# A change to a kernel

A Trainium2 kernel in Tile. Each change is traced through the code before it is run; then its result is given, and at the end why.

## The inputs

From the reference program:

~~~python
D_MODEL = 1024
BATCH = 1
SEQ = 512
DEPTH = 1
CHUNK = 64
N_META = 16
QBLK = 128
SB_HEADS = 8
SB_HEAD_DIM = D_MODEL // SB_HEADS
DF_HEADS = 8
DF_HEAD_DIM = D_MODEL // (2 * DF_HEADS)
SB_W = SB_HEADS * SB_HEAD_DIM
DF_QK_W = DF_HEADS * 2 * DF_HEAD_DIM
DF_V_W = DF_HEADS * 2 * DF_HEAD_DIM
IN_W = 3 * SB_W + 2 * DF_QK_W + DF_V_W
D_FF = -(-(8 * D_MODEL) // (3 * 256)) * 256
EPS = 1e-6
kernel_name = 'hybrid_stickbreak_diffattn_block'
_drawn_inputs = setup_inputs
def setup_inputs(seed: int = 0) -> dict:
    key = jax.random.key(seed)
    ks = jax.random.split(key, 20)
    f32 = jnp.float32
    nrm = lambda k, shape, scale: (jax.random.normal(k, shape, f32) * scale)
    gain = lambda k, shape: 1.0 + 0.05 * jax.random.normal(k, shape, f32)
    return {
        'x': jax.random.normal(ks[0], (BATCH, SEQ, D_MODEL), f32),
        'meta': nrm(ks[1], (N_META, D_MODEL), 1.0),
        'norm_mix_g': gain(ks[2], (DEPTH, D_MODEL)),
        'w_in': nrm(ks[3], (DEPTH, D_MODEL, IN_W), D_MODEL ** -0.5),
        'w_gate': nrm(ks[4], (DEPTH, D_MODEL, 2 * D_MODEL), D_MODEL ** -0.5),
        'b_gate': nrm(ks[5], (DEPTH, 2 * D_MODEL), 0.1),
        'lam_q1': nrm(ks[6], (DEPTH, DF_HEAD_DIM), 0.1),
        'lam_k1': nrm(ks[7], (DEPTH, DF_HEAD_DIM), 0.1),
        'lam_q2': nrm(ks[8], (DEPTH, DF_HEAD_DIM), 0.1),
        'lam_k2': nrm(ks[9], (DEPTH, DF_HEAD_DIM), 0.1),
        'subln_g': gain(ks[10], (DEPTH, 2 * DF_HEAD_DIM)),
        'w_br_sb': nrm(ks[11], (DEPTH, SB_W, D_MODEL), SB_W ** -0.5),
        'w_br_df': nrm(ks[12], (DEPTH, DF_V_W, D_MODEL), DF_V_W ** -0.5),
        'w_out': nrm(ks[13], (DEPTH, D_MODEL, D_MODEL), D_MODEL ** -0.5),
        'norm_ffn_g': gain(ks[14], (DEPTH, D_MODEL)),
        'w_ffn_gate': nrm(ks[15], (DEPTH, D_MODEL, D_FF), D_MODEL ** -0.5),
        'w_ffn_up': nrm(ks[16], (DEPTH, D_MODEL, D_FF), D_MODEL ** -0.5),
        'w_ffn_down': nrm(ks[17], (DEPTH, D_FF, D_MODEL), D_FF ** -0.5),
        'norm_final_g': gain(ks[18], (D_MODEL,)),
    }
def setup_inputs(seed=0):
    import zlib
    import numpy as np
    out = dict(_drawn_inputs(seed))
    spreads = {}
    factors = {'lam_q1': 172.336, 'lam_k2': 200.0, 'lam_k1': 8.0}
    for name, (base, spread) in spreads.items():
        noise = np.random.default_rng([zlib.crc32(name.encode()), seed]).standard_normal(out[name].shape)
        drawn = base * np.exp(spread * noise) if base else spread * noise
        out[name] = __import__('jax').numpy.asarray(drawn.astype(out[name].dtype))
    for name, factor in factors.items():
        out[name] = (out[name] * factor).astype(out[name].dtype)
    return out
~~~

## The kernel

This version passes the check below. Parts that the changes do not touch are left out, as marked.

~~~python
import math
from contextlib import ExitStack
import concourse.bass as bass
import concourse.tile as tile
from concourse import mybir
from concourse.masks import make_identity
from concourse._compat import with_exitstack
F32 = mybir.dt.float32
F32R = mybir.dt.float32r
BF16 = mybir.dt.bfloat16
AF = mybir.ActivationFunctionType
ALU = mybir.AluOpType
AX = mybir.AxisListType
P = 128
D = 1024
SEQ = 512
NM = 16
L = NM + SEQ
KT = D // P
HL = L // 2
NH = 8
NQ = SEQ // P
DFF = 2816
NFF = DFF // P
EPS = 1e-6
LAM_INIT = 0.8 - 0.6 * math.exp(-0.3 * 0)
SB_SCALE = 128 ** -0.5
DF_SCALE = 0.125
BIG = 1.0e30
EVAC = 150
WARM = 14
STAGE, READY = 5, 3
@with_exitstack
def block_kernel(ctx: ExitStack, tc: tile.TileContext, x, meta, norm_mix_g, w_in, w_gate, b_gate,
                 lam_q1, lam_k1, lam_q2, lam_k2, subln_g, w_br_sb, w_br_df, w_out, norm_ffn_g,
                 w_ffn_gate, w_ffn_up, w_ffn_down, norm_final_g, out):
    nc = tc.nc
    PSUM = bass.MemoryType.PSUM
    w_in, w_gate, w_br_sb, w_br_df, w_out = (w[0].rearrange("(kt p) c -> p kt c", p=P) for w in (w_in, w_gate, w_br_sb, w_br_df, w_out))
    w_fg, w_fu, w_fd = (w[0].rearrange("(kt p) c -> p kt c", p=P) for w in (w_ffn_gate, w_ffn_up, w_ffn_down))
    const = ctx.enter_context(tc.tile_pool(name="const", bufs=1))
    wpool = ctx.enter_context(tc.tile_pool(name="wpool", bufs=4))
    xtp = ctx.enter_context(tc.tile_pool(name="xtp", bufs=1))
    small = ctx.enter_context(tc.tile_pool(name="small", bufs=4))
    ps_z = ctx.enter_context(tc.tile_pool(name="ps_z", bufs=2, space=PSUM))
    ps_mm = ctx.enter_context(tc.tile_pool(name="ps_mm", bufs=2, space=PSUM))
    ps_tr = ctx.enter_context(tc.tile_pool(name="ps_tr", bufs=2, space=PSUM))
    def mm_tile():
        return ps_mm.tile([P, 512], F32, tag="mm", name="mm")
    def tr_tile():
        return ps_tr.tile([P, 512], F32, tag="tr", name="tr")
    def z_tile():
        return ps_z.tile([P, 2, 512], F32, tag="z", name="z")
    def use_table(name):
        tc.keep_in_program_order(nc.scalar.preload_act_table_set(name))
    LN_EXP = "natural_log_exp_and_others"
    use_table(LN_EXP)
    def split(hi, lo, src, lo_eng=None, hi_copy=None):
        (hi_copy or nc.scalar.copy)(hi, src)
        (lo_eng or nc.vector).tensor_tensor(lo, src, hi.bitcast(F32), op=ALU.subtract)
    stream = []
    def cols(key, view, c0):
        stream.append((key, view, c0, P, 0, KT))
    def rows(key, view, c0, k0):
        stream.append((key, view, c0, 512, k0, k0 + 2))
    for h in range(NH):
# ... lines 67 to 87 left out
    for half in range(2):
        for k0 in range(0, KT, 2):
            rows(("out", half, k0), w_out, half * 512, k0)
    for f in range(NFF):
        cols(("fg", f), w_fg, f * P)
        cols(("fu", f), w_fu, f * P)
    for half in range(2):
        for k0 in range(0, NFF, 2):
            rows(("down", half, k0), w_fd, half * 512, k0)
    staged, loaded = [], {}
    def stage(upto):
        for n in range(len(staged), min(len(stream), upto)):
            _, view, c0, cw, k0, k1 = stream[n]
            st = wpool.tile([P, k1 - k0, cw], F32, tag="wst", bufs=3, name="wst")
            staged.append(st)
            for a, b in ((0, 4), (4, 8)) if n < 2 else ((0, k1 - k0),):
                nc.sync.dma_start(st[:, a:b], view[:, k0 + a:k0 + b, c0:c0 + cw])
    def parts(n):
        k, _, _, cw, k0, k1 = stream[n]
        loaded[k] = tuple(wpool.tile([P, k1 - k0, cw], F32R, tag=t, name=t) for t in ("wh", "wl"))
        return loaded[k]
    def weights(key):
        at = next(i for i, c in enumerate(stream) if c[0] == key)
        stage(at + STAGE)
        for n in range(len(loaded), min(len(stream), at + READY)):
            wh, wl = parts(n)
            split(wh, wl, staged[n], nc.gpsimd if n < 3 else None)
        return loaded[key]
    def mm3(ps, pairs, start=True, stop=True):
        n = len(pairs)
        for i, (ah, al, bh, bl) in enumerate(pairs):
            nc.tensor.matmul(ps, lhsT=ah, rhs=bh, start=(start and i == 0), stop=False)
            nc.tensor.matmul(ps, lhsT=ah, rhs=bl, start=False, stop=False)
            nc.tensor.matmul(ps, lhsT=al, rhs=bh, start=False, stop=(stop and i == n - 1))
    def proj(ps, w, act, tok, ks=(0, KT)):
        (wh, wl), (ah, al) = w, act
        mm3(ps, [(wh[:, k], wl[:, k], ah[:, k, tok], al[:, k, tok]) for k in range(*ks)], ks[0] == 0, ks[1] == KT)
    def halves(key, act, tok, evac):
        cell = {}
        def first():
            cell["ps"] = mm_tile()
            proj(cell["ps"], weights(key), act, tok, (0, 4))
        def second():
            proj(cell["ps"], weights(key), act, tok, (4, KT))
            with tc.high_priority(offset=EVAC):
                evac(cell["ps"])
        return [first, second]
    xv = x[0].rearrange("(t p) d -> p t d", p=P)
    xT_h = xtp.tile([P, KT, L], F32R, tag="xT_h", name="xT_h")
    xT_l = xtp.tile([P, KT, L], F32R, tag="xT_l", name="xT_l")
    xT = (xT_h, xT_l)
    y_sb = xtp.tile([P, KT, SEQ], F32, tag="y_sb", name="y_sb")
    mid = ExitStack()
    opool = mid.enter_context(tc.tile_pool(name="opool", bufs=2))
    def gate_tile(br):
        return opool.tile([P, SEQ], F32, tag=f"sg{br}", name="sg")
    start = ExitStack()
    sp = start.enter_context(tc.tile_pool(name="startup", bufs=1))
    xs = sp.tile([P, NQ, D], F32, name="xs")
    xn = opool.tile([P, NQ, D], F32, tag="y_df", name="xn", bufs=1)
    prow = sp.tile([33, P], F32, name="prow")
    mt = sp.tile([NM, D], F32, name="mt")
    lam4 = opool.tile([P, 4, 64], F32, tag="sg0", name="lam4")
    nc.scalar.dma_start(mt, meta)
    nc.scalar.dma_start(prow[0:8], norm_mix_g[0].rearrange("(r c) -> r c", c=P))
    nc.scalar.dma_start(prow[8:16], norm_ffn_g[0].rearrange("(r c) -> r c", c=P))
    nc.scalar.dma_start(prow[16:32], b_gate[0].rearrange("(r c) -> r c", c=P))
    nc.scalar.dma_start(prow[32:33], subln_g)
    for t in range(NQ):
        for a in ((0, 1) if t == NQ - 1 else (0,)):
            b = slice(a * 512, D if t < NQ - 1 else (a + 1) * 512)
            nc.sync.dma_start(xs[:, t, b], xv[:, t, b])
    stage(3)
    for i, v in enumerate((lam_q1, lam_k1, lam_q2, lam_k2)):
        nc.gpsimd.dma_start(lam4[:, i], v.broadcast_to([P, 64]))
    ident = const.tile([P, P], F32, name="ident")
    make_identity(nc, ident)
    mask_b = const.tile([P, 144], BF16, name="mask_b")
    nc.gpsimd.memset(mask_b, 0.0)
    nc.gpsimd.affine_select(out=mask_b, in_=mask_b, pattern=[[-1, 144]], compare_op=ALU.is_gt,
                            fill=-BIG, base=0, channel_multiplier=1)
    dist = const.tile([P, L], F32, name="dist")
    nc.gpsimd.iota(dist, pattern=[[-1, L]], base=16 + 384, channel_multiplier=1, allow_small_or_imprecise_dtypes=True)
    ident_b = const.tile([P, P], BF16, name="ident_b")
    ones_r = const.tile([P, P], F32R, name="ones_r")
    onesf = const.tile([P, P], F32, name="onesf")
    eps_t = const.tile([P, 1], F32, name="eps_t")
    pcol = const.tile([P, 33], F32, name="pcol")
    g_mix, g_ffn, bg = pcol[:, 0:8], pcol[:, 8:16], pcol[:, 16:32]
    def rstd(ss, rows_=P, more=None):
        v = small.tile([P, 1], F32, tag="rs_v", name="rs_v")
        r = small.tile([P, 1], F32, tag="rs_r", name="rs_r")
        u = small.tile([P, 1], F32, tag="rs_u", name="rs_u")
        v, r, u = v[0:rows_], r[0:rows_], u[0:rows_]
        nc.scalar.activation(r, ss, AF.Ln, scale=1.0 / D, bias=eps_t[0:rows_] if more is None else more)
        nc.vector.tensor_scalar(v, ss, 1.0 / D, EPS if more is None else more, op0=ALU.mult, op1=ALU.add)
        nc.scalar.activation(r, r, AF.Exp, scale=-0.5)
        nc.vector.scalar_tensor_tensor(u, r, r, v, op0=ALU.mult, op1=ALU.mult)
        nc.vector.tensor_scalar(u, u, -0.5, 1.5, op0=ALU.mult, op1=ALU.add)
        nc.vector.tensor_tensor(r, r, u, op=ALU.mult)
        return r
    E = mybir.EngineType
    order = ExitStack()
    order.enter_context(tc.manual_schedule(engines={E.PE, E.DVE, E.Activation}))
    warm = sp.tile([P, 512], BF16, name="warm")
    nc.vector.memset(warm, 0.0)
    nc.vector.memset(eps_t, EPS)
    nc.vector.memset(onesf, 1.0 / P)
    nc.vector.tensor_copy(ones_r, onesf)
    nc.vector.tensor_copy(ident_b, ident)
    for _ in range(WARM):
        nc.tensor.matmul(mm_tile(), lhsT=warm[:, 0:P], rhs=warm, start=True, stop=True)
    zt = [z_tile() for _ in range(2)]
    banks = [zt[0][:, 0], zt[0][:, 1], zt[1][:, 0], zt[1][:, 1], tr_tile(), tr_tile()]
    def turn_x(t, ks):
        for k in ks:
            nc.tensor.transpose(banks[k][:, t * P:(t + 1) * P], xn[:, t, k * P:(k + 1) * P], ident)
    def evac_x(k):
        nc.scalar.activation(xT_h[:, k, NM:L], banks[k], AF.Copy, scale=g_mix[:, k:k + 1])
        nc.vector.scalar_tensor_tensor(xT_l[:, k, NM:L], banks[k], g_mix[:, k:k + 1], xT_h[:, k, NM:L].bitcast(F32),
                                       op0=ALU.mult, op1=ALU.subtract)
    def meta_rows():
        sqm = sp.tile([P, D], F32, tag="sqj", name="sqm", bufs=2)
        ssm = small.tile([NM, 1], F32, tag="ssm", name="ssm")
        nc.scalar.activation(sqm[0:NM], mt, AF.Square, accum_out=ssm)
        nc.vector.tensor_scalar(mt, mt, rstd(ssm, NM), None, op0=ALU.mult)
        nc.tensor.transpose(pm[:, 256:289], prow, ident[0:33, 0:33])
        nc.vector.tensor_copy(pcol, pm[:, 256:289])
        for k in range(KT):
            nc.tensor.transpose(pm[:, k * NM:(k + 1) * NM], mt[:, k * P:(k + 1) * P], ident[0:NM, 0:NM])
        mT = sp.tile([P, KT, NM], F32, name="mT")
        nc.vector.tensor_tensor(mT, pm[:, 0:KT * NM].rearrange("p (k c) -> p k c", c=NM),
                                g_mix.unsqueeze(2).broadcast_to([P, KT, NM]), op=ALU.mult)
        split(xT_h[:, :, 0:NM], xT_l[:, :, 0:NM], mT)
    pm = mm_tile()
    w0, w1 = parts(0), parts(1)
    for t in range(NQ):
        sq = sp.tile([P, D], F32, tag="sqj", name="sqj", bufs=2)
        ss = small.tile([P, 1], F32, tag="ss", name="ss")
        if t < NQ - 1:
            nc.scalar.activation(sq, xs[:, t], AF.Square, accum_out=ss)
            r = rstd(ss)
            nc.vector.tensor_scalar(xn[:, t], xs[:, t], r, None, op0=ALU.mult)
        else:
            s2 = small.tile([P, 1], F32, tag="s2", name="s2")
            nc.vector.tensor_tensor_reduce(sq[:, 0:512], xs[:, t, 0:512], xs[:, t, 0:512], scale=1.0, scalar=0.0,
                                           op0=ALU.mult, op1=ALU.add, accum_out=s2)
            nc.vector.tensor_scalar(s2, s2, 1.0 / D, EPS, op0=ALU.mult, op1=ALU.add)
            nc.scalar.activation(sq[:, 512:D], xs[:, t, 512:D], AF.Square, accum_out=ss)
            nc.vector.tensor_copy(w0[0][:, 0:4], staged[0][:, 0:4])
            nc.gpsimd.tensor_tensor(w0[1][:, 0:4], staged[0][:, 0:4], w0[0][:, 0:4].bitcast(F32), op=ALU.subtract)
            r = rstd(ss, P, s2)
            nc.vector.tensor_scalar(xn[:, t, 0:512], xs[:, t, 0:512], r, None, op0=ALU.mult)
            nc.scalar.activation(xn[:, t, 512:D], xs[:, t, 512:D], AF.Copy, scale=r)
        turn_x(t, range(6))
        if t == 0:
            meta_rows()
            banks.append(mm_tile())
        turn_x(t, (6,))
    nc.vector.tensor_copy(w0[0][:, 4:8], staged[0][:, 4:8])
    nc.gpsimd.tensor_tensor(w0[1][:, 4:8], staged[0][:, 4:8], w0[0][:, 4:8].bitcast(F32), op=ALU.subtract)
    for k in range(7):
        evac_x(k)
    nc.scalar.copy(w1[0][:, 0:4], staged[1][:, 0:4])
    nc.gpsimd.tensor_tensor(w1[1][:, 0:4], staged[1][:, 0:4], w1[0][:, 0:4].bitcast(F32), op=ALU.subtract)
    start.close()
    QT = slice(NM, L)
    ALL = slice(0, SEQ)
    y_df = opool.tile([P, KT, SEQ], F32, tag="y_df", name="y_df", bufs=1)
    att = ExitStack()
    ap_ = att.enter_context(tc.tile_pool(name="att", bufs=1))
    def kv_units(key, evac):
        def unit(hf):
            s = slice(hf * HL, (hf + 1) * HL)
            ps = mm_tile()
            proj(ps[:, 0:HL], weights(key), xT, s)
            with tc.high_priority(offset=EVAC):
                evac(ps[:, 0:HL], s)
        return [lambda: unit(0), lambda: unit(1)]
    def v_units(key, d):
        vT = ap_.tile([P, L], F32, tag="vT", bufs=1, name="vT")
        def turn():
            vf = ap_.tile([P, 5, P], F32, tag="vf", bufs=2, name="vf")
            pt, p5 = tr_tile(), tr_tile()
            for j in range(4):
                nc.tensor.transpose(pt[:, j * P:(j + 1) * P], vT[:, j * P:(j + 1) * P], ident)
            nc.scalar.copy(vf[:, 0:4], pt.rearrange("p (j c) -> p j c", c=P))
            nc.tensor.transpose(p5[0:NM, 0:P], vT[:, 4 * P:L], ident)
            nc.scalar.copy(vf[0:NM, 4], p5[0:NM, 0:P])
            vh = ap_.tile([P, 3, P], F32R, tag="vh", bufs=2, name="vh")
            vl = ap_.tile([P, 3, P], F32R, tag="vl", bufs=2, name="vl")
            split(vh, vl, vf[:, 0:3], lo_eng=nc.gpsimd)
            d["v"] = (vf, vh, vl)
        return kv_units(key, lambda ps, s: nc.scalar.copy(vT[:, s], ps)), turn
    def attn_out(blocks, d, lo_rows):
        qn = P - lo_rows
        a_h = ap_.tile([P, 3, 512], F32R, tag="a_h", name="a_h")
        a_l = ap_.tile([P, 3, 512], F32R, tag="a_l", name="a_l")
        a_f = ap_.tile([P, P], F32, tag="a_f", name="a_f")
        a_s = ap_.tile([NM, 4, 64], F32, tag="a_s", name="a_s")
        def turn(js):
            for j in js:
                n = 512 - j * P
                pt = tr_tile()
                for t in range(j, NQ):
                    nc.tensor.transpose(pt[:, (t - j) * P:(t - j + 1) * P], blocks(t, j * P, (j + 1) * P), ident)
                if j < 3:
                    nc.scalar.copy(a_h[:, j, 0:n], pt[:, 0:n])
                    nc.vector.tensor_tensor(a_l[:, j, 0:n], pt[:, 0:n], a_h[:, j, 0:n].bitcast(F32), op=ALU.subtract)
                else:
                    nc.scalar.copy(a_f, pt[:, 0:P])
        def turn_rest():
            turn((2, 3))
            pt = tr_tile()
            for t in range(NQ):
                b = blocks(t, (t + 1) * P, (t + 1) * P + NM)
                nc.tensor.transpose(pt[0:NM, t * qn:(t + 1) * qn], b[lo_rows:P], ident[lo_rows:P, lo_rows:P])
            nc.scalar.copy(a_s[:, :, 0:qn], pt[0:NM, 0:4 * qn].rearrange("p (t q) -> p t q", q=qn))
        def weighted():
            vf, vh, vl = d["v"]
            ps = z_tile()[:, 0]
            for j in range(3):
                n = 512 - j * P
                mm3(ps[:, j * P:512], [(vh[:, j], vl[:, j], a_h[:, j, 0:n], a_l[:, j, 0:n])], j == 0, False)
            nc.tensor.matmul(ps[:, 3 * P:512], lhsT=vf[:, 3], rhs=a_f, start=False, stop=False)
            for t in range(NQ):
                nc.tensor.matmul(ps[:, t * P + lo_rows:(t + 1) * P], lhsT=vf[0:NM, t + 1], rhs=a_s[:, t, 0:qn],
                                 start=False, stop=(t == NQ - 1))
            return ps
        return lambda: turn((0, 1)), turn_rest, weighted
    def sb_units(h):
        d = {}
        qh = ap_.tile([P, SEQ], F32R, tag="qh", bufs=2, name="qh")
        ql = ap_.tile([P, SEQ], F32R, tag="ql", bufs=2, name="ql")
        kh = ap_.tile([P, L], F32R, tag="kh", bufs=2, name="kh")
        kl = ap_.tile([P, L], F32R, tag="kl", bufs=2, name="kl")
        d["q"], d["k"] = (qh, ql), (kh, kl)
        def q_evac(ps):
            nc.scalar.activation(qh, ps, AF.Copy, scale=SB_SCALE)
            nc.vector.scalar_tensor_tensor(ql, ps, SB_SCALE, qh.bitcast(F32), op0=ALU.mult, op1=ALU.subtract)
        def k_evac(ps, s):
            nc.scalar.copy(kh[:, s], ps)
            nc.vector.tensor_tensor(kl[:, s], ps, kh[:, s].bitcast(F32), op=ALU.subtract)
        vu, turn = v_units(("sb", h, 2), d)
        return d, halves(("sb", h, 0), xT, QT, q_evac) + kv_units(("sb", h, 1), k_evac) + vu, turn
    def sb_head(h, d, o_h, o_l):
        qh, ql = d["q"]
        kh, kl = d["k"]
        zA, zB = z_tile(), z_tile()
        def score(o, t, k0, k1, mo, mn):
            q = slice(t * P, (t + 1) * P)
            mm3(o, [(qh[:, q], ql[:, q], kh[:, k0:k1], kl[:, k0:k1])], stop=(mn == 0))
            if mn:
                nc.tensor.matmul(o[:, mo:mo + mn], lhsT=ident_b, rhs=mask_b[:, 0:mn], start=False, stop=True)
        score(zA[:, 0, 0:256], 0, 0, 256, NM, P)
        score(zA[:, 0, 144:416], 1, 0, 272, NM + P, P)
        score(zA[:, 1, 0:416], 2, 0, 416, NM + 2 * P, 144)
        score(zB[:, 0, 0:HL], 3, 0, HL, 0, 0)
        score(zB[:, 1, 0:HL], 3, HL, L, 400 - HL, P)
        res = []
        for z, n in ((zA, 416), (zB, HL)):
            zz = z[:, :, 0:n]
            e = ap_.tile([P, 2, n], F32, tag=("w2" if n == 416 else "w1"), name="e")
            s = ap_.tile([P, 2, n], F32, tag=("w3" if n == 416 else "w0"), name="s")
            nc.scalar.activation(e, zz, AF.Abs)
            nc.scalar.activation(e, e, AF.Exp, scale=-1.0)
            nc.scalar.activation(e, e, AF.Ln, bias=1.0)
            nc.vector.scalar_tensor_tensor(s, zz, 0.0, e, op0=ALU.max, op1=ALU.add)
            sf = s.rearrange("p a b -> p (a b)")
            for a, b in (((0, 144), (144, 416), (416, 832)) if n == 416 else ((0, L),)):
                f = sf[:, a:b][:, ::-1]
                nc.vector.tensor_tensor_scan(f, f, f, 0.0, op0=ALU.add, op1=ALU.bypass)
            nc.vector.tensor_tensor(s, zz, s, op=ALU.subtract)
            nc.scalar.activation(s, s, AF.Exp)
            res.append(sf)
        base = ((0, 0), (0, 144), (0, 416), (1, 0))
        t1, t2, av = attn_out(lambda t, k0, k1: res[base[t][0]][:, base[t][1] + k0:base[t][1] + k1], d, 96)
        yield 3
        t1()
        yield 1
        t2()
        yield 1
        ps = av()
        nc.scalar.copy(o_h, ps)
        nc.vector.tensor_tensor(o_l, ps, o_h.bitcast(F32), op=ALU.subtract)
    def df_units(h):
        d = {}
        hs = (slice(0, 64), slice(64, 128))
        q = [ap_.tile([P, SEQ], F32R, tag=("qh", "ql")[c], bufs=2, name=f"dq{c}") for c in range(2)]
        k = [ap_.tile([P, 2, L], F32R, tag=("kh", "kl")[c], bufs=2, name=f"dk{c}") for c in range(2)]
        d["q"], d["k"] = q, k
        def q_evac(ps):
            for c in range(2):
                a, b = hs[c], hs[1 - c]
                nc.scalar.activation(q[c][a], ps[a], AF.Copy, scale=DF_SCALE)
                nc.vector.scalar_tensor_tensor(q[c][b], ps[a], DF_SCALE, q[c][a].bitcast(F32),
                                               op0=ALU.mult, op1=ALU.subtract)
        def k_evac(ps, s):
            for c in range(2):
                a = hs[c]
                nc.scalar.copy(k[c][a, 0, s], ps[a])
                nc.vector.tensor_tensor(k[c][a, 1, s], ps[a], k[c][a, 0, s].bitcast(F32), op=ALU.subtract)
                if s.stop == L:
                    nc.gpsimd.dma_start(k[c][hs[1 - c]].bitcast(F32), k[c][a].bitcast(F32))
        vu, turn = v_units(("df", h, 2), d)
        return d, halves(("df", h, 0), xT, QT, q_evac) + kv_units(("df", h, 1), k_evac) + vu, turn
    late = []
    def df_head(h, d, o_h, o_l):
        q, k = d["q"], d["k"]
        bias = ap_.tile([P, L], F32, tag="bias", name="bias")
        nc.gpsimd.tensor_scalar(bias, dist, -(2.0 ** -(h + 1)), None, op0=ALU.mult)
        mx = small.tile([P, NQ, 2], F32, tag="mx", name="mx")
        ls = small.tile([P, NQ, 2], F32, tag="ls", name="ls")
        prs = [ap_.tile([P, 2, 144 + t * P], F32, tag=f"w{t}", name="pr") for t in range(NQ)]
        def score(o, t, c, k0, k1):
            qs = slice(t * P, (t + 1) * P)
            nc.tensor.matmul(o, lhsT=q[c][:, qs], rhs=k[c][:, 0, k0:k1], start=True, stop=False)
            nc.tensor.matmul(o, lhsT=q[c][:, qs], rhs=k[c][:, 1, k0:k1], start=False, stop=True)
        def biased(t, c, zz, po, bb):
            nc.vector.tensor_tensor_reduce(po, zz, bb, scale=1.0, scalar=-3.0e38, op0=ALU.add, op1=ALU.max,
                                           accum_out=mx[:, t, c:c + 1])
        def scores(t):
            n = 144 + t * P
            z = z_tile()
            for c in range(2):
                score(z[:, c, 0:max(n, 256)], t, c, 0, max(n, 256))
            for c in range(2):
                biased(t, c, z[:, c, 0:n], prs[t][:, c], bias[:, L - n:L])
            maps(t)
        def scores3(c):
            two = lambda v: v.rearrange("p (a b) -> p a b", a=2)
            z = z_tile()
            for hf in range(2):
                score(z[:, hf, 0:HL], 3, c, hf * HL, (hf + 1) * HL)
            biased(3, c, z[:, :, 0:HL], two(prs[3][:, c]), two(bias))
        def maps(t):
            pr = prs[t]
            nm = small.tile([P, 2], F32, tag="nm", name="nm")
            nc.vector.tensor_scalar(nm, mx[:, t], -1.0, None, op0=ALU.mult)
            for c in range(2):
                nc.scalar.activation(pr[:, c], pr[:, c], AF.Exp, bias=nm[:, c:c + 1], accum_out=ls[:, t, c:c + 1])
            rc = small.tile([P, 2], F32, tag="rc", name="rc")
            nc.vector.reciprocal(rc, ls[:, t])
            nc.vector.tensor_tensor(rc[:, 1:2], rc[:, 1:2], nlam, op=ALU.mult)
            nc.vector.tensor_scalar(pr[:, 0], pr[:, 0], rc[:, 0:1], csc, op0=ALU.mult, op1=ALU.mult)
            nc.vector.scalar_tensor_tensor(pr[:, 0], pr[:, 1], rc[:, 1:2], pr[:, 0], op0=ALU.mult, op1=ALU.add)
# ... lines 434 to 450 left out
        ps = av()
        of = ap_.tile([P, SEQ], F32, tag="of", name="of")
        sq = ap_.tile([P, SEQ], F32, tag="sq", name="sq")
        sqh = ap_.tile([P, SEQ], F32R, tag="a_h", name="sqh")
        sql = ap_.tile([P, SEQ], F32R, tag="a_l", name="sql")
        nc.scalar.copy(of, ps)
        nc.gpsimd.tensor_tensor(sq, of, of, op=ALU.mult)
        split(sqh, sql, sq, lo_eng=nc.gpsimd)
        def norm():
            pv = tr_tile()
            nc.tensor.matmul(pv, lhsT=ones_r, rhs=sql, start=True, stop=False)
            nc.tensor.matmul(pv, lhsT=ones_r, rhs=sqh, start=False, stop=True)
            nc.scalar.activation(sq, pv, AF.Ln, bias=eps_c)
            nc.scalar.activation(sq, sq, AF.Exp, scale=-0.5)
            nc.vector.scalar_tensor_tensor(sq, pv, var_max, sq, op0=ALU.is_le, op1=ALU.mult)
            nc.vector.tensor_tensor(of, of, sq, op=ALU.mult)
            nc.scalar.activation(o_h, of, AF.Copy, scale=g_sub)
            nc.vector.scalar_tensor_tensor(o_l, of, g_sub, o_h.bitcast(F32), op0=ALU.mult, op1=ALU.subtract)
        late.append(norm)
    def y_units(name, y, i, o):
        def unit(fs):
            wh, wl = weights((name, i))
            for f in fs:
                ps = mm_tile()
                cs = slice(f % 4 * P, (f % 4 + 1) * P)
                mm3(ps, [(wh[:, k, cs], wl[:, k, cs], o[0][:, k], o[1][:, k]) for k in range(2)])
                if i < 2:
                    nc.scalar.copy(y[:, f], ps)
                else:
                    nc.vector.tensor_tensor(y[:, f], ps, y[:, f], op=ALU.add)
        f0 = i % 2 * 4
        return [lambda: unit((f0, f0 + 1)), lambda: unit((f0 + 2, f0 + 3))]
    def gate(br, f, dst, func):
        def evac(ps):
            nc.scalar.activation(dst, ps, func, bias=bg[:, br * 8 + f:br * 8 + f + 1])
        return halves(("gate", br, f), xT, QT, evac)
    todo = []
    d, units, turn = sb_units(0)
    units[0]()
    banks.append(z_tile()[:, 0])
    for t in range(NQ):
        turn_x(t, (7,))
    evac_x(7)
    nc.scalar.copy(w1[0][:, 4:8], staged[1][:, 4:8])
    nc.vector.tensor_tensor(w1[1][:, 4:8], staged[1][:, 4:8], w1[0][:, 4:8].bitcast(F32), op=ALU.subtract)
    units[1]()
    nc.scalar.activation(dist, dist, AF.Abs)
    nc.gpsimd.memset(dist[0:64, L - 64:L], BIG)
    g_sub = const.tile([P, 1], F32, name="g_sub")
    nc.vector.tensor_scalar(g_sub, pcol[:, 32:33], 1.0 - LAM_INIT, None, op0=ALU.mult)
    lp = opool.tile([P, 2, 64], F32, tag="sg1", name="lp")
    lv = lam4.rearrange("p (a b) c -> p a b c", b=2)
    nc.vector.tensor_tensor(lp, lv[:, :, 0], lv[:, :, 1], op=ALU.mult)
    ls2 = small.tile([P, 2], F32, tag="ls2", name="ls2")
    nc.vector.tensor_reduce(ls2, lp, axis=AX.X, op=ALU.add)
    nc.scalar.activation(ls2, ls2, AF.Exp)
    nlam = const.tile([P, 1], F32, name="nlam")
    nc.vector.tensor_scalar(nlam, ls2[:, 1:2], ls2[:, 0:1], -LAM_INIT, op0=ALU.subtract, op1=ALU.add)
    csc = const.tile([P, 1], F32, name="csc")
    eps_c = const.tile([P, 1], F32, name="eps_c")
    var_max = const.tile([P, 1], F32, name="var_max")
    nc.scalar.activation(csc, nlam, AF.Abs)
    nc.vector.tensor_scalar(csc, csc, 1.0, None, op0=ALU.max)
    nc.vector.reciprocal(csc, csc)
    nc.vector.tensor_tensor(nlam, nlam, csc, op=ALU.mult)
    nc.vector.tensor_scalar(eps_c, csc, csc, EPS, op0=ALU.mult, op1=ALU.mult)
    nc.vector.tensor_scalar(eps_c, eps_c, 1.0e-37, None, op0=ALU.max)
    nc.vector.tensor_scalar(var_max, csc, 3.4028234e38 / P, csc, op0=ALU.mult, op1=ALU.mult)
    order.close()
    for u in units[2:]:
        u()
    turn()
    sg0 = [gate_tile(br) for br in range(2)]
    for br in range(2):
        name, y, head = (("y_sb", y_sb, sb_head), ("y_df", y_df, df_head))[br]
        for h in range(NH):
            if h % 2 == 0:
                o = [opool.tile([P, 2, SEQ], F32R, tag=t, name=t) for t in ("o_h", "o_l")]
            if h + 1 < NH:
                nd, units, turn = (sb_units, df_units)[br](h + 1)
            elif br == 0:
                nd, units, turn = df_units(0)
            else:
                units, turn = [], None
            more = todo.pop(0) if todo else []
            if turn is None:
                units = more + gate(0, 0, sg0[0], AF.Identity) + gate(1, 0, sg0[1], AF.Identity)
            else:
                units = units + more[0:1] + [turn] + more[1:]
            for n in head(h, d, o[0][:, h % 2], o[1][:, h % 2]):
                for _ in range(min(n, len(units))):
# ... lines 542 to 547 left out
    sg1 = [gate_tile(br) for br in range(2)]
# ... lines 549 to 553 left out
    for units in todo:
# ... lines 555 to 559 left out
    mgp = mid.enter_context(tc.tile_pool(name="mgp", bufs=1))
    mg_h = mgp.tile([P, KT, SEQ], F32R, name="mg_h")
    mg_l = mgp.tile([P, KT, SEQ], F32R, name="mg_l")
# ... lines 563 to 572 left out
    hres = xtp.tile([P, NQ, D], F32, tag="y_sb", name="hres")
    for t in range(NQ):
        nc.gpsimd.dma_start(hres[:, t], xv[:, t])
    ssq = [small.tile([P, 2], F32, tag=f"ssq{t}", bufs=2, name="ssq") for t in range(NQ)]
    def accumulate(pool, name, act, nk, half, tail, done):
        ah, al = act
        zt = [z_tile() for _ in range(2)]
        acc = [zt[t // 2][:, t % 2] for t in range(NQ)]
        cs = slice(half * 512, (half + 1) * 512)
        def step(k, t):
            wh, wl = weights((name, half, k // 2 * 2))
            q = slice(t * P, (t + 1) * P)
            mm3(acc[t], [(ah[:, k, q], al[:, k, q], wh[:, k % 2], wl[:, k % 2])], k == 0, k == nk - 1)
        for k in range(nk - tail):
            for t in range(NQ):
                step(k, t)
        for t in range(NQ):
            for k in range(nk - tail, nk):
                step(k, t)
            nc.vector.tensor_tensor(hres[:, t, cs], hres[:, t, cs], acc[t], op=ALU.add)
            sq = pool.tile([P, 512], F32, tag="sq", bufs=2, name="sq")
            nc.scalar.activation(sq, hres[:, t, cs], AF.Square, accum_out=ssq[t][:, half:half + 1])
            if half == 0:
                s0 = ssq[t][:, 0:1]
                nc.vector.tensor_scalar(s0, s0, 1.0 / D, EPS, op0=ALU.mult, op1=ALU.add)
            done(t)
    hT_h = xtp.tile([P, KT, SEQ], F32R, tag="xT_h", name="hT_h")
    hT_l = xtp.tile([P, KT, SEQ], F32R, tag="xT_l", name="hT_l")
    hT = (hT_h, hT_l)
    with tc.tile_pool(name="outp", bufs=1) as op_:
        hn = op_.tile([P, NQ, D], F32, name="hn")
        def normed(t):
            r = rstd(ssq[t][:, 1:2], P, ssq[t][:, 0:1])
            nc.vector.tensor_scalar(hn[:, t], hres[:, t], r, None, op0=ALU.mult)
        accumulate(op_, "out", (mg_h, mg_l), KT, 0, 0, lambda t: None)
        accumulate(op_, "out", (mg_h, mg_l), KT, 1, 4, normed)
        def turned(tp):
            cs = slice(tp * 256, (tp + 1) * 256)
            for k in range(0, KT, 2):
                pt = tr_tile()
                for i in range(2):
                    for t in range(2):
                        nc.tensor.transpose(pt[:, (2 * i + t) * P:(2 * i + t + 1) * P],
                                            hn[:, 2 * tp + t, (k + i) * P:(k + i + 1) * P], ident)
                for i in range(2):
                    g = g_ffn[:, k + i:k + i + 1]
                    p = pt[:, i * 256:(i + 1) * 256]
                    nc.scalar.activation(hT_h[:, k + i, cs], p, AF.Copy, scale=g)
                    nc.vector.scalar_tensor_tensor(hT_l[:, k + i, cs], p, g, hT_h[:, k + i, cs].bitcast(F32),
                                                   op0=ALU.mult, op1=ALU.subtract)
        turned(0)
        early = [mm_tile(), mm_tile()]
        for ps, key in zip(early, (("fg", 0), ("fu", 0))):
            proj(ps[:, 0:256], weights(key), hT, slice(0, 256))
        turned(1)
        for ps, key in zip(early, (("fg", 0), ("fu", 0))):
# ... lines 629 to 631 left out
    with tc.tile_pool(name="ffn", bufs=1) as fp:
        aT_h = fp.tile([P, NFF, SEQ], F32R, name="aT_h")
        aT_l = fp.tile([P, NFF, SEQ], F32R, name="aT_l")
        gF = fp.tile([P, D], F32, name="gF")
        nc.gpsimd.dma_start(gF, norm_final_g.rearrange("(o d) -> o d", o=1).broadcast_to([P, D]))
        for f in range(NFF):
            if f == 0:
                pg, pu = early
            else:
                pg = mm_tile()
                proj(pg, weights(("fg", f)), hT, ALL)
            sg = fp.tile([P, SEQ], F32, tag="sg", bufs=2, name="sg")
            nc.scalar.activation(sg, pg, AF.Silu)
            if f:
                pu = mm_tile()
                proj(pu, weights(("fu", f)), hT, ALL)
            nc.vector.tensor_tensor(sg, pu, sg, op=ALU.mult)
            split(aT_h[:, f], aT_l[:, f], sg)
        use_table(LN_EXP)
        ov = out[0].rearrange("(t p) d -> p t d", p=P)
        def finish(t):
            r = rstd(ssq[t][:, 1:2], P, ssq[t][:, 0:1])
            for half in range(2):
                cs = slice(half * 512, (half + 1) * 512)
                nc.vector.scalar_tensor_tensor(hres[:, t, cs], hres[:, t, cs], r, gF[:, cs], op0=ALU.mult, op1=ALU.mult)
                (nc.sync, nc.scalar)[half].dma_start(ov[:, t, cs], hres[:, t, cs])
        ssq = [small.tile([P, 2], F32, tag=f"ssq{t}", bufs=2, name="ssq") for t in range(NQ)]
        accumulate(fp, "down", (aT_h, aT_l), NFF, 0, 0, lambda t: None)
        accumulate(fp, "down", (aT_h, aT_l), NFF, 1, 6, finish)
_INS = ['x', 'meta', 'norm_mix_g', 'w_in', 'w_gate', 'b_gate', 'lam_q1', 'lam_k1', 'lam_q2', 'lam_k2', 'subln_g',
        'w_br_sb', 'w_br_df', 'w_out', 'norm_ffn_g', 'w_ffn_gate', 'w_ffn_up', 'w_ffn_down', 'norm_final_g']
_OUTS = [((1, SEQ, D), 'float32')]
def kernel(**inputs):
    import numpy as _np
    import concourse.bacc as _bacc
    import concourse.tile as _tile
    from concourse import mybir as _mybir
    from concourse.bass_utils import run_bass_kernel_spmd as _run
    nc = _bacc.Bacc("TRN2", target_bir_lowering=False, num_devices=1)
    arrays, args = {}, []
    for name in _INS:
        a = _np.ascontiguousarray(inputs[name])
        arrays[f"in_{name}_dram"] = a
        args.append(nc.dram_tensor(f"in_{name}_dram", a.shape, _mybir.dt.from_np(a.dtype), kind="ExternalInput").ap())
    for i, (shape, dtype) in enumerate(_OUTS):
        dt = _mybir.dt.from_np(_np.dtype(dtype))
        args.append(nc.dram_tensor(f"out_{i}_dram", shape, dt, kind="ExternalOutput").ap())
# ... lines 679 to 684 left out
~~~

## The check

Each version is built for the chip and then run in the instruction-level simulator with its race detector on. The run must end, and the outputs must be finite and agree with the reference within bounds. A version can fail by a data race, a semaphore race, a deadlock, NaN or inf, wrong values, a read of memory that it has not written, or a refusal by the build. The simulator fills memory that was never written with NaN and refuses most reads of bytes that still belong to an earlier tile. Tile gives a tile its slot at its first write; tiles of one tag take their slots in the order in which the code first writes them, while other ready work may be reordered; a deadlock over slots is found when the kernel is built.

## Change 1, to the kernel above

~~~diff
--- before.py
+++ after.py
@@ -122,8 +122,17 @@
     def proj(ps, w, act, tok, ks=(0, KT)):
         (wh, wl), (ah, al) = w, act
         mm3(ps, [(wh[:, k], wl[:, k], ah[:, k, tok], al[:, k, tok]) for k in range(*ks)], ks[0] == 0, ks[1] == KT)
-    def halves(key, act, tok, evac):
+    def halves(key, act, tok, evac, by_token=False):
         cell = {}
+        def piece(hf):
+            if hf == 0:
+                cell["ps"] = mm_tile()
+            cs = slice(hf * 256, (hf + 1) * 256)
+            proj(cell["ps"][:, cs], weights(key), act, slice(tok.start + cs.start, tok.start + cs.stop))
+            if hf:
+                evac(cell["ps"])
+        if by_token:
+            return [lambda: piece(0), lambda: piece(1)]
         def first():
             cell["ps"] = mm_tile()
             proj(cell["ps"], weights(key), act, tok, (0, 4))
@@ -141,119 +150,49 @@
     opool = mid.enter_context(tc.tile_pool(name="opool", bufs=2))
     def gate_tile(br):
         return opool.tile([P, SEQ], F32, tag=f"sg{br}", name="sg")
-    start = ExitStack()
-    sp = start.enter_context(tc.tile_pool(name="startup", bufs=1))
-    xs = sp.tile([P, NQ, D], F32, name="xs")
-    xn = opool.tile([P, NQ, D], F32, tag="y_df", name="xn", bufs=1)
-    prow = sp.tile([33, P], F32, name="prow")
-    mt = sp.tile([NM, D], F32, name="mt")
+    xs = opool.tile([P, NQ, D], F32, tag="y_df", name="xs", bufs=1)
+    prow = opool.tile([33, P], F32, tag="sg1", name="prow")
+    mt = opool.tile([P, P], F32, tag="sg1", name="mt")
     lam4 = opool.tile([P, 4, 64], F32, tag="sg0", name="lam4")
-    nc.scalar.dma_start(mt, meta)
     nc.scalar.dma_start(prow[0:8], norm_mix_g[0].rearrange("(r c) -> r c", c=P))
+    nc.scalar.dma_start(mt, meta.rearrange("m (k c) -> (m k) c", c=P))
+    for t in range(2):
+        for a in range(2):
+            nc.sync.dma_start(xs[:, t, a * 512:(a + 1) * 512], xv[:, t, a * 512:(a + 1) * 512])
+    stage(2)
+    for t in range(2, NQ):
+        nc.sync.dma_start(xs[:, t], xv[:, t])
+    stage(3)
     nc.scalar.dma_start(prow[8:16], norm_ffn_g[0].rearrange("(r c) -> r c", c=P))
     nc.scalar.dma_start(prow[16:32], b_gate[0].rearrange("(r c) -> r c", c=P))
     nc.scalar.dma_start(prow[32:33], subln_g)
-    for t in range(NQ):
-        for a in ((0, 1) if t == NQ - 1 else (0,)):
-            b = slice(a * 512, D if t < NQ - 1 else (a + 1) * 512)
-            nc.sync.dma_start(xs[:, t, b], xv[:, t, b])
-    stage(3)
     for i, v in enumerate((lam_q1, lam_k1, lam_q2, lam_k2)):
         nc.gpsimd.dma_start(lam4[:, i], v.broadcast_to([P, 64]))
     ident = const.tile([P, P], F32, name="ident")
     make_identity(nc, ident)
     mask_b = const.tile([P, 144], BF16, name="mask_b")
-    nc.gpsimd.memset(mask_b, 0.0)
-    nc.gpsimd.affine_select(out=mask_b, in_=mask_b, pattern=[[-1, 144]], compare_op=ALU.is_gt,
-                            fill=-BIG, base=0, channel_multiplier=1)
     dist = const.tile([P, L], F32, name="dist")
-    nc.gpsimd.iota(dist, pattern=[[-1, L]], base=16 + 384, channel_multiplier=1, allow_small_or_imprecise_dtypes=True)
     ident_b = const.tile([P, P], BF16, name="ident_b")
     ones_r = const.tile([P, P], F32R, name="ones_r")
     onesf = const.tile([P, P], F32, name="onesf")
     eps_t = const.tile([P, 1], F32, name="eps_t")
     pcol = const.tile([P, 33], F32, name="pcol")
     g_mix, g_ffn, bg = pcol[:, 0:8], pcol[:, 8:16], pcol[:, 16:32]
-    def rstd(ss, rows_=P, more=None):
-        v = small.tile([P, 1], F32, tag="rs_v", name="rs_v")
-        r = small.tile([P, 1], F32, tag="rs_r", name="rs_r")
-        u = small.tile([P, 1], F32, tag="rs_u", name="rs_u")
-        v, r, u = v[0:rows_], r[0:rows_], u[0:rows_]
-        nc.scalar.activation(r, ss, AF.Ln, scale=1.0 / D, bias=eps_t[0:rows_] if more is None else more)
-        nc.vector.tensor_scalar(v, ss, 1.0 / D, EPS if more is None else more, op0=ALU.mult, op1=ALU.add)
+    def rstd(ss, n=1, scale=1.0 / D, more=None):
+        v, r, u = (small.tile([P, n], F32, tag=f"rs_{c}{n}", name="rs", bufs=2) for c in "vru")
+        nc.scalar.activation(r, ss, AF.Ln, scale=scale, bias=eps_t if more is None else more)
+        nc.vector.tensor_scalar(v, ss, scale, EPS if more is None else more, op0=ALU.mult, op1=ALU.add)
         nc.scalar.activation(r, r, AF.Exp, scale=-0.5)
-        nc.vector.scalar_tensor_tensor(u, r, r, v, op0=ALU.mult, op1=ALU.mult)
+        if n == 1:
+            nc.vector.scalar_tensor_tensor(u, r, r, v, op0=ALU.mult, op1=ALU.mult)
+        else:
+            nc.vector.tensor_tensor(u, r, r, op=ALU.mult)
+            nc.vector.tensor_tensor(u, u, v, op=ALU.mult)
         nc.vector.tensor_scalar(u, u, -0.5, 1.5, op0=ALU.mult, op1=ALU.add)
         nc.vector.tensor_tensor(r, r, u, op=ALU.mult)
         return r
-    E = mybir.EngineType
-    order = ExitStack()
-    order.enter_context(tc.manual_schedule(engines={E.PE, E.DVE, E.Activation}))
-    warm = sp.tile([P, 512], BF16, name="warm")
-    nc.vector.memset(warm, 0.0)
-    nc.vector.memset(eps_t, EPS)
-    nc.vector.memset(onesf, 1.0 / P)
-    nc.vector.tensor_copy(ones_r, onesf)
-    nc.vector.tensor_copy(ident_b, ident)
-    for _ in range(WARM):
-        nc.tensor.matmul(mm_tile(), lhsT=warm[:, 0:P], rhs=warm, start=True, stop=True)
-    zt = [z_tile() for _ in range(2)]
-    banks = [zt[0][:, 0], zt[0][:, 1], zt[1][:, 0], zt[1][:, 1], tr_tile(), tr_tile()]
-    def turn_x(t, ks):
-        for k in ks:
-            nc.tensor.transpose(banks[k][:, t * P:(t + 1) * P], xn[:, t, k * P:(k + 1) * P], ident)
-    def evac_x(k):
-        nc.scalar.activation(xT_h[:, k, NM:L], banks[k], AF.Copy, scale=g_mix[:, k:k + 1])
-        nc.vector.scalar_tensor_tensor(xT_l[:, k, NM:L], banks[k], g_mix[:, k:k + 1], xT_h[:, k, NM:L].bitcast(F32),
-                                       op0=ALU.mult, op1=ALU.subtract)
-    def meta_rows():
-        sqm = sp.tile([P, D], F32, tag="sqj", name="sqm", bufs=2)
-        ssm = small.tile([NM, 1], F32, tag="ssm", name="ssm")
-        nc.scalar.activation(sqm[0:NM], mt, AF.Square, accum_out=ssm)
-        nc.vector.tensor_scalar(mt, mt, rstd(ssm, NM), None, op0=ALU.mult)
-        nc.tensor.transpose(pm[:, 256:289], prow, ident[0:33, 0:33])
-        nc.vector.tensor_copy(pcol, pm[:, 256:289])
-        for k in range(KT):
-            nc.tensor.transpose(pm[:, k * NM:(k + 1) * NM], mt[:, k * P:(k + 1) * P], ident[0:NM, 0:NM])
-        mT = sp.tile([P, KT, NM], F32, name="mT")
-        nc.vector.tensor_tensor(mT, pm[:, 0:KT * NM].rearrange("p (k c) -> p k c", c=NM),
-                                g_mix.unsqueeze(2).broadcast_to([P, KT, NM]), op=ALU.mult)
-        split(xT_h[:, :, 0:NM], xT_l[:, :, 0:NM], mT)
-    pm = mm_tile()
-    w0, w1 = parts(0), parts(1)
-    for t in range(NQ):
-        sq = sp.tile([P, D], F32, tag="sqj", name="sqj", bufs=2)
-        ss = small.tile([P, 1], F32, tag="ss", name="ss")
-        if t < NQ - 1:
-            nc.scalar.activation(sq, xs[:, t], AF.Square, accum_out=ss)
-            r = rstd(ss)
-            nc.vector.tensor_scalar(xn[:, t], xs[:, t], r, None, op0=ALU.mult)
-        else:
-            s2 = small.tile([P, 1], F32, tag="s2", name="s2")
-            nc.vector.tensor_tensor_reduce(sq[:, 0:512], xs[:, t, 0:512], xs[:, t, 0:512], scale=1.0, scalar=0.0,
-                                           op0=ALU.mult, op1=ALU.add, accum_out=s2)
-            nc.vector.tensor_scalar(s2, s2, 1.0 / D, EPS, op0=ALU.mult, op1=ALU.add)
-            nc.scalar.activation(sq[:, 512:D], xs[:, t, 512:D], AF.Square, accum_out=ss)
-            nc.vector.tensor_copy(w0[0][:, 0:4], staged[0][:, 0:4])
-            nc.gpsimd.tensor_tensor(w0[1][:, 0:4], staged[0][:, 0:4], w0[0][:, 0:4].bitcast(F32), op=ALU.subtract)
-            r = rstd(ss, P, s2)
-            nc.vector.tensor_scalar(xn[:, t, 0:512], xs[:, t, 0:512], r, None, op0=ALU.mult)
-            nc.scalar.activation(xn[:, t, 512:D], xs[:, t, 512:D], AF.Copy, scale=r)
-        turn_x(t, range(6))
-        if t == 0:
-            meta_rows()
-            banks.append(mm_tile())
-        turn_x(t, (6,))
-    nc.vector.tensor_copy(w0[0][:, 4:8], staged[0][:, 4:8])
-    nc.gpsimd.tensor_tensor(w0[1][:, 4:8], staged[0][:, 4:8], w0[0][:, 4:8].bitcast(F32), op=ALU.subtract)
-    for k in range(7):
-        evac_x(k)
-    nc.scalar.copy(w1[0][:, 0:4], staged[1][:, 0:4])
-    nc.gpsimd.tensor_tensor(w1[1][:, 0:4], staged[1][:, 0:4], w1[0][:, 0:4].bitcast(F32), op=ALU.subtract)
-    start.close()
     QT = slice(NM, L)
     ALL = slice(0, SEQ)
-    y_df = opool.tile([P, KT, SEQ], F32, tag="y_df", name="y_df", bufs=1)
     att = ExitStack()
     ap_ = att.enter_context(tc.tile_pool(name="att", bufs=1))
     def kv_units(key, evac):
@@ -329,7 +268,7 @@
             nc.scalar.copy(kh[:, s], ps)
             nc.vector.tensor_tensor(kl[:, s], ps, kh[:, s].bitcast(F32), op=ALU.subtract)
         vu, turn = v_units(("sb", h, 2), d)
-        return d, halves(("sb", h, 0), xT, QT, q_evac) + kv_units(("sb", h, 1), k_evac) + vu, turn
+        return d, halves(("sb", h, 0), xT, QT, q_evac, h == 0) + kv_units(("sb", h, 1), k_evac) + vu, turn
     def sb_head(h, d, o_h, o_l):
         qh, ql = d["q"]
         kh, kl = d["k"]
@@ -484,16 +423,94 @@
         def evac(ps):
             nc.scalar.activation(dst, ps, func, bias=bg[:, br * 8 + f:br * 8 + f + 1])
         return halves(("gate", br, f), xT, QT, evac)
-    todo = []
+    E = mybir.EngineType
+    order = ExitStack()
+    order.enter_context(tc.manual_schedule(engines={E.PE, E.DVE, E.Activation}))
+    warm = opool.tile([P, 512], BF16, tag="o_l", name="warm")
+    nc.vector.memset(warm, 0.0)
+    nc.vector.memset(eps_t, EPS)
+    nc.vector.memset(onesf, 1.0 / P)
+    for _ in range(WARM):
+        nc.tensor.matmul(mm_tile(), lhsT=warm[:, 0:P], rhs=warm, start=True, stop=True)
+    junk = opool.tile([P, 2, 512], F32, tag="o_l", name="junk")
+    diag = opool.tile([P, NQ, P], F32, tag="o_h", name="diag")
+    def scale_x(t):
+        s1, s2 = (small.tile([P, 1], F32, tag=f"ss{i}", name="ss", bufs=2) for i in range(2))
+        nc.scalar.activation(junk[:, 0], xs[:, t, 0:512], AF.Square, accum_out=s1)
+        nc.vector.tensor_tensor_reduce(junk[:, 1], xs[:, t, 512:D], xs[:, t, 512:D], scale=1.0, scalar=0.0,
+                                       op0=ALU.mult, op1=ALU.add, accum_out=s2)
+        nc.vector.tensor_scalar(s2, s2, 1.0 / D, EPS, op0=ALU.mult, op1=ALU.add)
+        nc.vector.tensor_scalar(diag[:, t], ident, rstd(s1, more=s2), None, op0=ALU.mult)
+    def turn_x(bank, t, ks):
+        for k in ks:
+            nc.tensor.matmul(bank[:, k % 2 * 256 + t % 2 * P:k % 2 * 256 + (t % 2 + 1) * P],
+                             lhsT=xs[:, t, k * P:(k + 1) * P], rhs=diag[:, t], start=True, stop=True)
+    def evac_x(bank, half, k):
+        cs = slice(NM + half * 256, NM + (half + 1) * 256)
+        p = bank[:, k % 2 * 256:(k % 2 + 1) * 256]
+        nc.scalar.activation(xT_h[:, k, cs], p, AF.Copy, scale=g_mix[:, k:k + 1])
+        nc.vector.scalar_tensor_tensor(xT_l[:, k, cs], p, g_mix[:, k:k + 1], xT_h[:, k, cs].bitcast(F32),
+                                       op0=ALU.mult, op1=ALU.subtract)
+    pm = mm_tile()
+    w0, w1, w2 = parts(0), parts(1), parts(2)
+    def split_part(n, hi, lo, a, b):
+        wh, wl = loaded[stream[n][0]]
+        hi(wh[:, a:b], staged[n][:, a:b])
+        lo(wl[:, a:b], staged[n][:, a:b], wh[:, a:b].bitcast(F32), op=ALU.subtract)
+    scale_x(0)
+    z = z_tile()
+    tb = [z[:, 0], z[:, 1], tr_tile(), tr_tile()]
+    nc.tensor.transpose(pm[:, 0:P], mt, ident)
+    sqm = opool.tile([P, P], F32, tag="o_h", name="sqm")
+    nc.scalar.activation(sqm, pm[:, 0:P], AF.Square)
+    for j in range(4):
+        turn_x(tb[j], 0, (2 * j, 2 * j + 1))
+    scale_x(1)
+    nc.tensor.matmul(pm[:, 128:256], lhsT=onesf, rhs=sqm, start=True, stop=True)
+    nc.tensor.transpose(pm[:, 256:264], prow[0:8], ident[0:8, 0:8])
+    nc.vector.tensor_copy(g_mix, pm[:, 256:264])
+    split_part(0, nc.vector.tensor_copy, nc.gpsimd.tensor_tensor, 0, 4)
+    split_part(0, nc.vector.tensor_copy, nc.gpsimd.tensor_tensor, 4, 8)
     d, units, turn = sb_units(0)
+    for j in range(4):
+        turn_x(tb[j], 1, (2 * j, 2 * j + 1))
+        for k in (2 * j, 2 * j + 1):
+            evac_x(tb[j], 0, k)
     units[0]()
-    banks.append(z_tile()[:, 0])
-    for t in range(NQ):
-        turn_x(t, (7,))
-    evac_x(7)
-    nc.scalar.copy(w1[0][:, 4:8], staged[1][:, 4:8])
-    nc.vector.tensor_tensor(w1[1][:, 4:8], staged[1][:, 4:8], w1[0][:, 4:8].bitcast(F32), op=ALU.subtract)
+    ssm = small.tile([P, NM], F32, tag="rs_r16", name="ssm", bufs=2)
+    nc.vector.tensor_reduce(ssm, pm[:, 128:256].rearrange("p (m k) -> p m k", k=KT), axis=AX.X, op=ALU.add)
+    rm = rstd(ssm, NM, 1.0 * P / D)
+    gm = opool.tile([P, NM, KT], F32, tag="o_h", name="gm")
+    nc.vector.tensor_tensor(gm, pm[:, 0:P].rearrange("p (m k) -> p m k", k=KT),
+                            rm.unsqueeze(2).broadcast_to([P, NM, KT]), op=ALU.mult)
+    nc.vector.tensor_tensor(gm, gm, g_mix.unsqueeze(1).broadcast_to([P, NM, KT]), op=ALU.mult)
+    gk = gm.rearrange("p m k -> p k m")
+    split(xT_h[:, :, 0:NM], xT_l[:, :, 0:NM], gk)
+    split_part(1, nc.scalar.copy, nc.gpsimd.tensor_tensor, 0, 4)
+    split_part(1, nc.scalar.copy, nc.gpsimd.tensor_tensor, 4, 8)
+    z = z_tile()
+    tb = [z[:, 0], z[:, 1], tr_tile(), tr_tile()]
+    scale_x(2)
+    units[2]()
+    for j in range(4):
+        turn_x(tb[j], 2, (2 * j, 2 * j + 1))
+    split_part(2, nc.scalar.copy, nc.gpsimd.tensor_tensor, 0, 8)
+    scale_x(3)
+    units[4]()
+    for j in range(4):
+        turn_x(tb[j], 3, (2 * j, 2 * j + 1))
+        for k in (2 * j, 2 * j + 1):
+            evac_x(tb[j], 1, k)
     units[1]()
+    units[3]()
+    nc.tensor.transpose(pm[:, 256:289], prow, ident[0:33, 0:33])
+    nc.vector.tensor_copy(pcol[:, 8:33], pm[:, 264:289])
+    nc.gpsimd.memset(mask_b, 0.0)
+    nc.gpsimd.affine_select(out=mask_b, in_=mask_b, pattern=[[-1, 144]], compare_op=ALU.is_gt,
+                            fill=-BIG, base=0, channel_multiplier=1)
+    nc.gpsimd.iota(dist, pattern=[[-1, L]], base=16 + 384, channel_multiplier=1, allow_small_or_imprecise_dtypes=True)
+    nc.vector.tensor_copy(ones_r, onesf)
+    nc.vector.tensor_copy(ident_b, ident)
     nc.scalar.activation(dist, dist, AF.Abs)
     nc.gpsimd.memset(dist[0:64, L - 64:L], BIG)
     g_sub = const.tile([P, 1], F32, name="g_sub")
@@ -517,9 +534,10 @@
     nc.vector.tensor_scalar(eps_c, eps_c, 1.0e-37, None, op0=ALU.max)
     nc.vector.tensor_scalar(var_max, csc, 3.4028234e38 / P, csc, op0=ALU.mult, op1=ALU.mult)
     order.close()
-    for u in units[2:]:
-        u()
+    y_df = opool.tile([P, KT, SEQ], F32, tag="y_df", name="y_df", bufs=1)
+    units[5]()
     turn()
+    todo = []
     sg0 = [gate_tile(br) for br in range(2)]
     for br in range(2):
         name, y, head = (("y_sb", y_sb, sb_head), ("y_df", y_df, df_head))[br]
@@ -602,7 +620,7 @@
     with tc.tile_pool(name="outp", bufs=1) as op_:
         hn = op_.tile([P, NQ, D], F32, name="hn")
         def normed(t):
-            r = rstd(ssq[t][:, 1:2], P, ssq[t][:, 0:1])
+            r = rstd(ssq[t][:, 1:2], more=ssq[t][:, 0:1])
             nc.vector.tensor_scalar(hn[:, t], hres[:, t], r, None, op0=ALU.mult)
         accumulate(op_, "out", (mg_h, mg_l), KT, 0, 0, lambda t: None)
         accumulate(op_, "out", (mg_h, mg_l), KT, 1, 4, normed)
@@ -650,7 +668,7 @@
         use_table(LN_EXP)
         ov = out[0].rearrange("(t p) d -> p t d", p=P)
         def finish(t):
-            r = rstd(ssq[t][:, 1:2], P, ssq[t][:, 0:1])
+            r = rstd(ssq[t][:, 1:2], more=ssq[t][:, 0:1])
             for half in range(2):
                 cs = slice(half * 512, (half + 1) * 512)
                 nc.vector.scalar_tensor_tensor(hres[:, t, cs], hres[:, t, cs], r, gF[:, cs], op0=ALU.mult, op1=ALU.mult)
~~~

### Trace

1. Hunks in order.
 - `halves` gains `by_token`: two 256-token pieces share one `mm` PSUM tile.
 - The startup pool goes. `xs` takes `y_df`, `prow` and `mt` take `sg1`, and the loads are reordered.
 - `rstd` becomes `n` wide with tags `rs_v1`, `rs_r16` and so on.
 - The old transposes, `meta_rows`, and the early `y_df` tile are removed.
 - `sb_units` passes `h == 0`.
 - A new startup block uses `warm`/`junk` (tag `o_l`), `diag`/`sqm`/`gm` (tag `o_h`), `pm` (tag `mm`), `z` and `tr` tiles, and `parts(0..2)`. It calls the units in the order 0, 2, 4, 1, 3, with `units[5]` after `order.close()`.
 - `normed` and `finish` use the new `rstd` signature.

2. Is each piece of `by_token` arithmetically sound? `piece(0)` takes `cs` = 0:256 and token slice 16:272; `piece(1)` takes 256:512 and 272:528. Each runs k = 0..7 with start at the first matmul and stop at the last. The second start clears the written-bits of the whole bank, but columns 0:256 are complete by then and their data stay. The evacuation reads all 512 columns after both. No fault in the values.

3. Do the loads and the meta path compute the right thing? `mt` has row m*8+k and 128 columns, so `nc.tensor.transpose(pm[:, 0:P], mt, ident)` gives column m*8+k. `sqm` is its square. `onesf` is 1/128, so the matmul gives sums over c divided by 128. The reduction over k then gives the row sum divided by 128, and `rstd(ssm, NM, 1.0 * P / D)` multiplies by 128/1024, giving the mean. `gk` is [P, 8, 16], matching `xT_h[:, :, 0:NM]`. The path agrees with a per-token norm.

4. Is the x path right? `diag` is `ident` scaled per partition by the token's rstd; `xs[:, t, k-block].T @ diag` is the scaled transpose. `turn_x` puts k even at bank columns 0:256 and k odd at 256:512, and t%2 picks the 128 columns. `evac_x(tb[j], half, k)` reads the same columns. The repeated `start=True` never meets a partial accumulation, because each of these matmuls is a group by itself. Values close; the operands are fp32 from SBUF into PSUM, which is legal.

5. Are SBUF slots reused safely? Tag `o_h` has two slots, for `diag`, `sqm`, `gm`. `sqm` is last read by the `onesf` matmul, before `gm` is written, so a free slot exists although `diag` lives on; slots are taken from a free pool. Tag `rs_r16` has `ssm` and `r`: two slots. `lp` takes `sg1` after the last `prow` transpose. `y_df` follows the last read of `xs` in `turn_x` with t = 3. These hold.

6. Are PSUM slots sufficient? The pools are `ps_z` 2 tiles of 2 banks, `ps_mm` 2 of 1, `ps_tr` 2 of 1: eight banks in all, so nothing is spare. For `tr`, the first `tb` pair is released by `evac_x` on half 0 before the second pair is first written, in program order. For `z`, two are used.

7. Now `mm`, with `bufs=2`, by hand in PE order:
 - 14 warm tiles come and go.
 - `pm = mm_tile()` is first written by the transpose of `mt`: slot one is taken. Its last accesses are `nc.tensor.transpose(pm[:, 256:289], prow, ident[0:33, 0:33])` and the copy `pcol[:, 8:33]`, both after `units[3]()`.
 - `units[0]()` is `piece(0)`: `cell["ps"] = mm_tile()`, slot two is taken. With `hf` = 0 there is no evacuation. Its last access is `evac(cell["ps"])` in `piece(1)`, that is `units[1]()`.
 - `units[2]()` is the first K unit: `ps = mm_tile()`, then `proj(ps[:, 0:HL], ...)`. A third live tile of a tag with two slots.

8. Can either slot be freed before that first write? `units[1]()` stands after `units[4]()` and after `turn_x` for t = 3; the `prow` transpose stands later still. All of these are PE instructions, and the block is inside `tc.manual_schedule(engines={E.PE, E.DVE, E.Activation})`, entered before `warm` and left at `order.close()` after all of them. PE is therefore held to the written order: the K matmul waits for a release that depends on PE instructions queued behind it. That is a cycle. Even without the fixed order, tiles of one tag are first written in code order, and with `pm` held, `units[2]` could only run once `piece(1)` was finished. The manual order excludes that.

9. Could the unit list be numbered so that `units[2]` is something else? `halves(...)` returns two lambdas, `kv_units` two, `vu` is another `kv_units` list of two. So 0 and 1 are the q pieces, 2 and 3 are K, 4 and 5 are V. The numbering confirms step 7. In the old code the q pieces ran as `units[0]`, `units[1]` before K, and `pm` was finished within `meta_rows`, so the old order never held three.

10. Do the weights add a second one? The order of `stream`'s early entries is in left-out lines. If it runs q, K, V of head 0 first, `weights` in `units[4]` has at = 2 and READY = 3, so it splits n = 3 and 4. The fifth `wh` needs the slot of entry 0, with four slots in `wpool`. Entry 0 is still needed by `units[1]`, which needs `evac_x` half 1 on ScalarE, queued behind that split. That would be another cycle, reached later and resting on unseen lines.

11. Does the build refuse anything sooner? GpSimd operands in the new startup block are `w*`, `staged`, `mask_b`, `dist`: all SBUF. The new `rstd` callers pass `more` by keyword, and the `n` = 16 form uses only `tensor_tensor` on [P, 16]. `prow[0:8]` with `ident[0:8, 0:8]` starts at partition 0. Nothing here stops the tracing before slots are assigned.

12. Weighing: the arithmetic and SBUF reuse hold. The third live `mm` tile at `units[2]()` is certain on every schedule that manual order allows, since both holders are released only by later PE work. The weight-slot cycle is second. The forecast is a deadlock over PSUM slots, found when the kernel is built.

Verdict before the run: it deadlocks (chance of passing: 3 in 100).

### Result

The version deadlocked.

~~~text
DeadlockException: Deadlock detected!
Tile mm_316 (needed by I-323, InstMatmult from kernel.py::119) is waiting for a slot of tag 'mm' (without tag= or offset=, a tile's tag is its name) of pool 'ps_mm' (bufs=2); all of that tag's slots are held by mm_161, mm_248.
Tile wst_375 (needed by I-376, InstDMACopy from kernel.py::104) is waiting for a slot of tag 'wst' (without tag= or offset=, a tile's tag is its name) of pool 'wpool' (bufs=3); all of that tag's slots are held by wst_101, wst_251, wst_317.
If the tiles on a line above must be live at the same time, raise bufs= for their tag or give some of them another tag.
  line 697, in kernel: with _tile.TileContext(nc) as tc:
~~~

## Trying a fix

Steps 7 and 8 found it: `mm_161` is `pm`, `mm_248` is `piece(0)`'s tile, and `mm_316` is the first K unit's. The repair moves `pm` to the idle `z` slot. The `wst` line follows from the stall; step 10's cycle likely comes next and is cured too.

~~~diff
--- before.py
+++ after.py
@@ -110,5 +110,5 @@
         at = next(i for i, c in enumerate(stream) if c[0] == key)
         stage(at + STAGE)
-        for n in range(len(loaded), min(len(stream), at + READY)):
+        for n in range(len(loaded), min(len(stream), at + READY - (at < 3))):
             wh, wl = parts(n)
             split(wh, wl, staged[n], nc.gpsimd if n < 3 else None)
@@ -452,5 +452,5 @@
         nc.vector.scalar_tensor_tensor(xT_l[:, k, cs], p, g_mix[:, k:k + 1], xT_h[:, k, cs].bitcast(F32),
                                        op0=ALU.mult, op1=ALU.subtract)
-    pm = mm_tile()
+    pm = z_tile()[:, 0]
     w0, w1, w2 = parts(0), parts(1), parts(2)
     def split_part(n, hi, lo, a, b):
~~~

`mm` then holds the q tile and one K or V tile. `z` holds `pm` and one `tb` tile; the second `tb` is written after the first half's evacuation. If entries 0 to 2 are head 0's q, K and V, `units[4]` splits only entry 3, filling the fourth weight slot; entry 4 waits for index 3. No space is added. A value fault that the deadlock hid remains the main risk. Chance of passing: 82 in 100.

The patched version passed the check.

The run confirms that the two edits together build and pass; the patched version was not run on a chip. The patch cures the fault. No run tested the `pm` hunk without the `READY` hunk, so no run showed step 10's cycle, and its weight order rests on left-out lines. If that order is q, K, V, the `READY` hunk moves the split of entry 3 from `units[2]()` to `units[4]()` and leaves entry 4 to the call for index 3. A fresh `mm` tile for the full `prow` transpose would be another place to mend the `mm` fault.

## Why change 1 failed

The rule is that a tag with two slots holds two live tiles, and that a first write inside `tc.manual_schedule`, on an engine that it lists, cannot wait for a release that needs work queued behind it on the same engine. In the kernel before the change, `pm` ended inside `meta_rows`, and both q pieces ran before K, so a slot was always free in time.

On a chip. The build stops while the instructions are being ordered, so no program exists and nothing reaches a chip.

The trace in hindsight. The trace's forecast was right; steps 7 and 8 decided it.

Step 10: "it splits n = 3 and 4" is false on the order that the step assumes. There `units[2]()` has at = 1 and already splits n = 3, so `units[4]()` splits only n = 4. That is still the fifth `wh`, so the cycle it describes stands in the code, though no run showed it; in the patched version `READY - (at < 3)` leaves n = 4 to a later call. The assumed order rests on left-out `stream` lines; the one `wst` tile made between `mm_316` and I-323 likely confirms it.

Step 11: "the `n` = 16 form uses only `tensor_tensor` on [P, 16]" is false: `rstd` also runs `tensor_scalar` and `activation` there.

To carry over. When a change reorders units inside a manual schedule, or moves a tile's last use later, count the live tiles of each tag, in PSUM and in SBUF, at every first write. Where all slots of the tag are held, check that at least one holder's release needs nothing that is queued behind that write on its engine.
